# A change to a kernel

A Trainium2 kernel in Tile. Each change is traced through the code before it is run; then its result is given, and at the end why.

## The inputs

From the reference program:

~~~python
D_MODEL = 1024
BATCH = 1
SEQ = 512
DEPTH = 2
HEAD_DIM = 64
ROPE_DIMS = HEAD_DIM // 4
ROPE_THETA = 500000.0
Q_BLOCK = 128
CONV_W = 3
CONV_WIDTH = 512
DIFF_HEADS = 4
DIFF_V_DIM = 2 * HEAD_DIM
NSA_HEADS = 8
NSA_GROUPS = 2
NSA_HPG = NSA_HEADS // NSA_GROUPS
CMP_BLOCK = 32
CMP_STRIDE = 16
SEL_BLOCK = 64
SEL_TOPK = 16
N_LOCAL_SEL = 2
WINDOW = 512
PHI_HIDDEN = 128
BRANCH_WIDTH = 512
N_BRANCHES = 3
D_FF = 2816
ALPHA = (2 * DEPTH) ** 0.25
BETA = (8 * DEPTH) ** -0.25
LN_EPS = 1e-5
NEG = -1e30
BIG = 1e30
COL_SIZES = (CONV_WIDTH, CONV_WIDTH, CONV_WIDTH,
             DIFF_HEADS * 2 * HEAD_DIM, DIFF_HEADS * 2 * HEAD_DIM, DIFF_HEADS * DIFF_V_DIM,
             NSA_HEADS * HEAD_DIM, 6 * NSA_GROUPS * HEAD_DIM, N_BRANCHES * NSA_HEADS,
             N_BRANCHES * D_MODEL)
D_IN = sum(COL_SIZES)
SPLIT_POINTS = tuple(int(c) for c in np.cumsum(COL_SIZES)[:-1])
GRID_W = 64
CTX_LEN = 256
EPS = 1e-6
NEG_2 = -1e30
FOURIER_WIDTH = D_MODEL // 2
NA_KH = 8
def setup_inputs(seed=0):
    out = dict(first_inputs(seed))
    for name, value in second_inputs(seed + 1).items():
        if name != "x":
            out[name + "_2"] = value
    return out
def setup_inputs(seed=0):
    import zlib
    import numpy as np
    out = dict(_drawn_inputs(seed))
    spreads = {}
    factors = {'diff_lambda': 6.265,
     'diff_subln': 8.0,
     'nsa_cmp_pos': 7.435,
     'ffn_conv_b': 5.475,
     'ada_b_2': 2.976,
     'norm1_g_2': 8.0,
     'norm2_g_2': 6.324,
     'ev_q_norm_2': 8.0,
     'ev_k_norm_2': 8.0,
     'ev_sink_2': 8.0,
     'od_q_norm_2': 8.0,
     'od_k_norm_2': 8.0,
     'od_rel_bias_2': 25.041}
    for name, (base, spread) in spreads.items():
        noise = np.random.default_rng([zlib.crc32(name.encode()), seed]).standard_normal(out[name].shape)
        drawn = base * np.exp(spread * noise) if base else spread * noise
        out[name] = __import__('jax').numpy.asarray(drawn.astype(out[name].dtype))
    for name, factor in factors.items():
        out[name] = (out[name] * factor).astype(out[name].dtype)
    return out
~~~

## The kernel

This version passes the check below. Parts that the changes do not touch are left out, as marked.

~~~python
import math
from contextlib import ExitStack
import numpy as np
import concourse.bass as bass
import concourse.tile as tile
from concourse import mybir
F32 = mybir.dt.float32
F32R = mybir.dt.float32r
BF = mybir.dt.bfloat16
AF = mybir.ActivationFunctionType
OP = mybir.AluOpType
AX = mybir.AxisListType
D = 1024
SEQ = 512
NT = SEQ // 128
KT = D // 128
DEPTH = 2
# ... lines 18 to 21 left out
BIG = 3e38
FF = 2816
FFT = FF // 128
PARTS = ((0, 10), (10, 22))
PARTSX = ((0, 8), (8, 16), (16, 22))
PARTSC = ((0, 6), (6, 12), (12, 18), (18, 22))
WRAW = 4
# ... lines 29 to 43 stand in the diff
def raw(ap):
    return ap.bitcast(F32)
class Gen:
    def __init__(self, ctx, tc, t):
        self.nc, self.tc, self.t = tc.nc, tc, t
        p = lambda n, b, **k: ctx.enter_context(tc.tile_pool(name=n, bufs=b, **k))
        self.cp = p("consts", 1)
        self.wp = p("wraw", WRAW)
        self.hp = p("wsplit", WSPLIT)
        self.pp = p("psum", 4, space=bass.MemoryType.PSUM)
        self.dp = p("scratch", 1, space=bass.MemoryType.DRAM)
        self.fq, self.budget, self.todo = [], 0.0, None
        self.bg, self.credit, self.rate = None, 0.0, 0.0
        nc = self.nc
        self.ident = self.const("ident")
        self.mhalf = self.cp.tile([128, 1], F32, name="mhalf", tag="mhalf")
# ... lines 60 to 71 stand in the diff
        return self.tile("R", name, [128, 512], F32R)[:, :n]
    def half(self, new, name, n):
        if name in self.pending:
            return self.pending.pop(name)[:, 256:256 + n]
        self.pending[name] = s = new(name)
        return s[:, :n]
    def FH(self, name, n=256):
        return self.half(self.F, name, n)
    def RH(self, name, n=256):
        return self.half(self.R, name, n)
    def small(self, name, shape, dt=F32, bufs=3):
        return self.ph.tile(list(shape), dt, name=name, tag=name, bufs=bufs)
    def P(self, tag="A", name="ps"):
        return self.pp.tile([128, 512], F32, name=name, tag=tag)
    def const(self, name, dt=F32, pool=None):
        src = self.t["c_" + name]
        pool = pool or self.cp
        if dt is F32:
            b = pool.tile(list(src.shape), F32, name=name, tag=name)
            self.load(b, src)
            return b
        if name not in ("ident",):
            b = pool.tile(list(src.shape), F32, name=name, tag=name)
            self.load(b, src)
        else:
            b = self.ident
        o = pool.tile(list(src.shape), dt, name=name + "n", tag=name + "n")
        self.nc.vector.tensor_copy(o, b)
        return o
    def load(self, dst, src):
        return self.nc.sync.dma_start(dst, src)
    def later(self, gen):
        self.fq.append(gen)
    def fill(self, us):
        self.budget = min(self.budget + us, us)
        while self.budget > 0 and self.fq:
            try:
                self.budget -= next(self.fq[0])
            except StopIteration:
                self.fq.pop(0)
    def drain(self, gen=None):
        if gen is not None:
            for _ in gen:
                pass
# ... lines 116 to 121 stand in the diff
        r = self.wp.tile([128, 1024], F32, name="wr", tag="wr")[:, :n]
        self.load(r, src)
        if held:
            c = shape[2]
            h, l = ([self.R("w" + a, c) for _ in range(shape[1])] for a in "hl")
            for k in range(shape[1]):
# ... lines 128 to 130 left out
        h = self.hp.tile([128, 1024], F32R, name="wh", tag="wh")[:, :n]
        l = self.hp.tile([128, 1024], F32R, name="wl", tag="wl")[:, :n]
        nc.scalar.copy(h, r)
        nc.vector.tensor_sub(l, r, raw(h))
        if self.bg is not None:
            self.credit += self.rate
            while self.credit >= 1.0:
                self.credit -= 1.0
                next(self.bg, None)
        return tuple(a.rearrange("p (a b) -> p a b", b=shape[2]) for a in (h, l))
    def split(self, src, hi, lo, scale=None):
# ... lines 142 to 148 left out
    def split_r(self, src, name, scale=None):
        n = src.shape[-1]
        if n == 512:
            a, b = self.R(name + "h"), self.R(name + "l")
        else:
            t = self.R(name)
            a, b = t[:, :n], t[:, 256:256 + n]
        self.split(src, a, b, scale=scale)
        return a, b
    def mm3(self, out, lh, ll, rh, rl, start, stop):
        mm = self.nc.tensor.matmul
        mm(out, lh, rh, start=start, stop=False)
        mm(out, lh, rl, start=False, stop=False)
        mm(out, ll, rh, start=False, stop=stop)
    def gemm_a(self, src, op, kt, n=SEQ, tag="G"):
        h, l = self.weight(src, (128, kt, 128))
        ps = self.P(tag)[:, :n]
# ... lines 166 to 170 left out
    def gemms_a(self, srcs, op, n=SEQ, tag="G"):
        kt, hd = KT, HEAD
        ws = [self.weight(src, (128, kt, 128)) for src in srcs[:hd]]
        ps = [self.P(tag)[:, :n] for _ in range(hd)]
        for a in range(2):
            ts = slice(a * n // 2, (a + 1) * n // 2)
# ... lines 177 to 181 left out
        for src in srcs[hd:]:
            yield self.get(self.gemm_a(src, op, kt, n))
    def gemm_b(self, srcs, cols, op, nt, done, outer=1, tag="G", head=0, there=None):
        kt = sum(n for _, n in srcs)
        ps = [self.P(tag)[:, :cols] for _ in range(nt)]
        k0, held = 0, []
        def step(i, k, h, l):
            xh, xl = op(k)
            ts = slice(i * 128, i * 128 + 128)
# ... lines 191 to 201 left out
        for c, (src, n) in enumerate(srcs):
# ... lines 203 to 220 left out
    def pairs(self, w, toks, done, whole=False, tag="G"):
        nb = len(toks) // 2
        ps = [self.P(tag) for _ in range(nb)]
        ws = []
        for c in range(2):
# ... lines 226 to 230 left out
            for j, k in ([(j, k) for j in js for k in ks] if whole else [(j, k) for k in ks for j in js]):
                (s, i), (h, l) = toks[j], ws[k // 4]
                ts = slice(i * 128, i * 128 + 128)
# ... lines 234 to 244 left out
    def transposed(self, xn, st, i, perm=False, ab=None):
        nc = self.nc
        for hf in range(2):
# ... lines 248 to 267 left out
            else:
                ts = slice(i * 128, i * 128 + 128)
# ... lines 270 to 272 left out
        for hf in range(2):
# ... lines 274 to 277 left out
        e.tensor_scalar(out, src, scale, eps, op0=OP.mult, op1=OP.add)
        e.tensor_tensor(out, out, self.mhalf.to_broadcast(list(out.shape)), op=OP.pow)
# ... lines 280 to 296 left out
        for hf in range(2):
# ... lines 298 to 318 left out
    def heads_t(self, z, c, ident=None):
        ps = self.P()
        for i in range(len(z)):
            self.nc.tensor.transpose(ps[:, i * 128:i * 128 + 128], z[i][:, c:c + 128], ident or self.ident)
        return ps[:, :len(z) * 128]
    def stack(self, ps, e, key, scale=None):
# ... lines 325 to 328 left out
        new = self.R if n > 256 else self.RH
        def hi(dst):
            if scale is None:
                nc.scalar.copy(dst, ps[own])
            else:
                nc.scalar.activation(dst, ps[own], AF.Copy, scale=scale[own])
        def lo(dst, h):
            if scale is None:
                nc.vector.tensor_sub(dst, ps[own], raw(h))
            else:
                nc.vector.scalar_tensor_tensor(dst, ps[own], scale[own], raw(h), op0=OP.mult, op1=OP.subtract)
        a = new("stk", n)
        hi(a[lower])
        if not key:
            lo(a[upper], a[lower])
            return a
        hi(a[upper])
        b = self.low(n)
        lo(b[lower], a[lower])
# ... lines 348 to 354 stand in the diff
        self.turn[n] += 1
        return self.lows[n][(self.turn[n] - 1) % self.bufs["L"]]
    def scores(self, out, q, k, ks, stop=True):
        mm = self.nc.tensor.matmul
        mm(out, q, k[0][:, ks], start=True, stop=False)
        mm(out, q, k[1][:, ks], start=False, stop=stop)
    def new_e(self):
        a, b, c = self.F("ea"), self.F("eb"), self.FH("ec")
        return [a[:, 0:128], c, a[:, 128:512], b]
    def causal_exp(self, qa, k, sums, fill):
        nc = self.nc
        es = self.new_e()
        for i in (3, 2, 1, 0):
            n = 128 * (i + 1)
            ps = self.P()
            self.scores(ps[:, :n], qa[:, i * 128:i * 128 + 128], k, slice(0, n), False)
            nc.tensor.matmul(ps[:, n - 128:n], self.identb, self.cmask, start=False, stop=True)
            nm = self.small("nmax", [128, 1], bufs=6)
# ... lines 373 to 377 left out
    def causal_pt(self, es, fill):
        nc = self.nc
        hl, where = [], {}
        for b, blocks in enumerate(self.PB):
# ... lines 382 to 393 left out
    def fold(self, y, po, odd, view=None):
        nc = self.nc
        own, oth = (slice(0, 64), slice(64, 128))[::-1 if odd else 1]
        v = view or (lambda a: a)
        nc.scalar.copy(y[own], v(po[oth]))
        nc.vector.tensor_add(y[own], y[own], v(po[own]))
    def over_sums(self, y, rc, ident, view=None):
        n = rc.shape[1]
        rb = self.F("rb") if n == NT else self.FH("rb")
        self.nc.gpsimd.tensor_copy(rb.rearrange("p (a d) -> p a d", d=64),
                                   rc.rearrange("p i e -> p (i e)")[:, :, None].to_broadcast([128, 2 * n, 64]))
        ps = self.P()[:, :n * 128]
        for i in range(n):
            self.nc.tensor.transpose(ps[:, i * 128:i * 128 + 128], rb[:, i * 128:i * 128 + 128], ident)
        v = view or (lambda a: a)
        self.nc.vector.tensor_mul(y, y, v(ps))
    def scale_rows(self, e, f):
        self.nc.vector.tensor_scalar(e, e, f, None, op0=OP.mult)
    def mixer1(self, l, xs, xin, xout, first):
# ... lines 413 to 425 left out
        zc, vst = [None] * NT, [None] * NT
        zq = [None] * NT
# ... lines 428 to 448 left out
        ya, yb, yc = [], [], []
# ... lines 450 to 467 left out
        def branch(b, ys, first=False, last=False):
            if b == 0:
                ys = [self.split_r(y, "ya") for y in ys]
            for j in range(KT):
                if j % 2 == 0:
                    wh, wl = self.weight(t["w_branch"][l, b, j // 2], (128, 4, 256))
# ... lines 474 to 490 left out
        self.drain(diff_proj(0, zd, vd))
# ... lines 492 to 505 left out
        for h in range(4):
# ... lines 507 to 555 left out
            self.drain()
# ... lines 557 to 572 left out
                w = self.wp.tile([128, 1024], F32, name="wr", tag="wr")
# ... lines 574 to 586 left out
        ps = self.P()
        nc.tensor.matmul(ps[:, 0:64], w2[:, 0].rearrange("p a d -> p (a d)"), hid[0], start=True, stop=True)
        kc = self.small("kc", [128, 2, 2, 32], F32R, bufs=1)
# ... lines 590 to 647 left out
            def s1(h, m):
                kk = (ks, kw)[m]
                sums = self.small("nsum", [128, NT])
                es = self.causal_exp(qs[h], kk, sums, NF[0])
                nc.vector.reciprocal(sums, sums)
                nc.vector.tensor_mul(sums, sums, ga[:, :, g * 4 + h, 1 + m])
                return es, sums
            def s2(es, rc):
                for i in range(NT):
                    self.scale_rows(es[i], rc[:, i:i + 1])
                return self.causal_pt(es, NF[1])
# ... lines 659 to 684 left out
        self.drain()
        self.drain(branch(2, yc, last=True))
# ... lines 687 to 695 left out
        for hf in range(2):
# ... lines 697 to 704 left out
            self.drain(self.gemm_b([(t["w_o"][l, hf, c], 2) for c in range(4)], 512, lambda k: mg[k], NT, dn,
                                   outer=OUTER if hf else 1, tag="G" if hf else "A"))
        self.after_all()
    def ffn1(self, l, xin, parts, whole, mid=None):
# ... lines 709 to 720 left out
        for p, (f0, f1) in enumerate(parts):
# ... lines 722 to 725 left out
            for f in range(f0, f1):
                c2 = []
# ... lines 728 to 746 left out
            for hf in range(2):
# ... lines 748 to 758 left out
                if end and hf:
                    self.drain(self.bg)
                    self.bg = None
                self.drain(self.gemm_b([(t["ffn_w_down"][l, hf, f0 // 2 + c], 2) for c in range(nk // 2)], 512,
# ... lines 763 to 765 left out
    def ada(self, l):
        nc, t = self.nc, self.t
        cb = []
# ... lines 769 to 777 left out
        for m in range(48):
            w = self.small("adaw", [128, D], bufs=2)
            self.load(w, t["ada_w_2"][l, m])
            for s in range(2):
# ... lines 782 to 784 left out
                nc.vector.scalar_tensor_tensor(j, w, 1.0, cb[s], op0=OP.mult, op1=OP.mult,
                                               accum_out=acc[s][:, m:m + 1])
# ... lines 787 to 811 left out
        for hf in range(2):
# ... lines 813 to 819 left out
        self.nc.scalar.activation(j, x, AF.Square, scale=1 / 32, accum_out=ss[:, hf:hf + 1])
# ... lines 821 to 838 left out
    def normed(self, z, ps, n, scale=1.0, then=None, pool=False):
# ... lines 840 to 856 left out
    def after_all(self, then=None):
        f, self.todo = self.todo, then
        if f is not None:
            f()
    def rope2(self, z, i, nh, tab):
# ... lines 862 to 866 left out
        for b in range(2):
            for a in range(2):
                e.tensor_mul(t5[:, :, a, b], z5[:, :, a, 1 - b], s5[:, None, a, b].to_broadcast([128, nh, 16]))
        z3 = z.rearrange("p (h d) -> p h d", d=64)
        e.tensor_mul(z3, z3, tab[:, i, 0:1, :].to_broadcast([128, nh, 64]))
# ... lines 872 to 890 stand in the diff
                nc.tensor.transpose(ps[:, o * 128:o * 128 + 128], es[i][0][:, a * 128:a * 128 + 128], ident)
# ... lines 892 to 905 stand in the diff
        u = [[None] * nt for _ in range(2)]
        ux = [[self.xp.tile([128, nt, 512], F32R, name="xu", tag="X", bufs=4) for _ in range(2)]
              for _ in range(2)] if nt == NT else None
        for i in range(nt):
            for gp in range(2):
                ps = self.P("G")
                ts = slice(i * 128, i * 128 + 128)
                for g in range(2):
                    h, l = ff[gp * 2 + g]
                    self.mm3(ps[:, g * 256:g * 256 + 256], h[:, ts], l[:, ts], self.dftc[0], self.dftc[1], True, True)
# ... lines 916 to 918 left out
                else:
                    u[gp][i] = self.split_r(ps, "u")
                yield 2.0
        if not ux:
            ps = [self.P("G")[:, :n] for _ in range(4)]
            for cs in range(2):
                wh, wl = self.weight(dft[cs], (128, nt, n))
# ... lines 926 to 933 left out
        ps = [self.P("G") for _ in range(4)]
        hn, hk = n // 2, nt // 2
        for par in range(2):
            wh, wl = self.weight(dft[par], (128, 2 * hk, hn))
# ... lines 938 to 955 left out
    def gated(self, srcs, op, nt, x, hf, g, tag, outer, after):
        nc = self.nc
        def dn(i, ps):
            if x[i][hf] is None:
                x[i][hf] = self.F("x")
                self.load(x[i][hf], self.xd[i, :, hf])
            self.gate_add(x[i][hf], ps, g[hf])
            if after is not None:
                after(i, hf)
        yield from self.gemm_b(srcs, 512, op, nt, dn, outer=outer, tag=tag)
        if after is not None:
            self.after_all()
# ... lines 968 to 978 left out
    def swiglu(self, l, st, x, g, after, parts):
        nc, t = self.nc, self.t
        op = lambda k: (st.op(0, k), st.op(1, k))
        ctx = st.nt < NT
        for p, (f0, f1) in enumerate(parts):
# ... lines 984 to 996 left out
            last = p == len(parts) - 1
# ... lines 998 to 1022 left out
    def sinks(self):
        sink = self.small("sink", [128, 2, 8], bufs=1)
# ... lines 1025 to 1027 left out
    def even_q(self, st, tabs, zq):
        def done(i, ps):
            zq[i] = self.F("zq")
            self.normed(zq[i], ps, 8, 0.125, tabs and (lambda: self.rope2(zq[i], i, 8, tabs[0])))
# ... lines 1032 to 1035 left out
    def even_kv(self, sc, sx, tab):
        zk, vst = [], []
        def done(b, ps):
            z = self.FH("zk")
            p3 = ps.rearrange("p (a c) -> p a c", a=2)
            def then():
                for a in range(2):
                    self.rope2(z[:, a * 128:a * 128 + 128], b * 2 - 2 + a, 2, tab)
            self.normed(z, p3[:, :, 0:128], 4, 1.0, then if b else None)
            zk.extend((z[:, :128], z[:, 128:]))
            for a in range(2):
                v = self.RH("vst").rearrange("p (g a) -> p g a", g=2)
                self.split(p3[:, a, 128:256].rearrange("p (g d) -> p g d", g=2), v[:, :, 0:64], v[:, :, 64:128])
                vst.append(v)
        self.drain(self.pairs(self.t["ev_w_in_kv_2"], [(sc, i) for i in range(2)] + [(sx, i) for i in range(NT)],
# ... lines 1051 to 1068 left out
    def sink_sum(self, out, nm, sums, sink, h, n):
        nc = self.nc
        sk = self.small("wsk", [128, NT])[:, :n]
        nc.scalar.activation(sk, nm, AF.Exp, bias=sink[:, 0, h:h + 1])
        for s in sums:
            nc.vector.tensor_add(sk, sk, s)
        nc.vector.reciprocal(out, sk)
    def even(self, sc, sx, y):
        nc, t = self.nc, self.t
        gcol = self.small("gcol", [128, 2], bufs=1)
        self.load(gcol, t["ev_qkcol_2"])
        sink = self.sinks()
        tabs = self.gain_tabs()
        zqc, zq, catc, ff, fo = [], [], [None] * KT, ([], []), ([], [])
        self.drain(self.even_q(sc, None, zqc))
        zkc, zk, vc, vst = self.even_kv(sc, sx, tabs[1])
        fill = [self.even_q(sx, tabs, zq), self.even_f((sc, sx), ff), self.fourier(ff[0], 2, t["c_dft256"], fo[0]),
                self.fourier(ff[1], NT, t["c_dft512"], fo[1])]
        for g in fill:
# ... lines 1088 to 1094 stand in the diff
            nm = self.small("cxnm", [128, 2])
            nc.vector.tensor_reduce(nm, ps.rearrange("p (i k) -> p i k", i=2), axis=AX.X, op=OP.max, negate=True)
            nc.vector.tensor_tensor(nm, nm, sink[:, 1, h:h + 1].to_broadcast([128, 2]), op=OP.min)
            e = self.F("e")
            sm = self.small("cxsm", [128, 2])
# ... lines 1100 to 1142 stand in the diff
        self.drain(self.mix_out(0, 1, sc, y, catc, t["ev_w_out_2"]))
        self.drain()
        def rest():
            s2 = Stream(self, sc.pool, 2)
            yield from self.swiglu(0, sc, y, lambda: self.mod(0, 1, 5),
                                   lambda: self.normed_after(y, s2, (1, 1, 0)), PARTSC)
            out.append(s2)
        out = []
# ... lines 1151 to 1188 stand in the diff
            cat[k] = self.split_r(yx[:, k - 4] if k > 3 else fo[1][k], "cat")
        self.drain(self.mix_out(0, 0, sx, None, cat, t["ev_w_out_2"]))
        return out[0]
    def mix_out(self, l, s, st, x, cat, w):
        g = self.mod(l, s, 2)
        ss = [None] * st.nt
        st.new()
        order = (2, 3, 0, 1) if l == 0 else (0, 1, 2, 3)
        keep = x is not None
        x = x or [[self.F("x") for _ in range(2)] for _ in range(NT)]
        if not keep:
            for hf in range(2):
                for i in range(NT):
                    self.load(x[i][hf], self.xd[i, :, hf])
# ... lines 1203 to 1211 left out
        for hf in range(2):
# ... lines 1213 to 1215 left out
    def odd(self, sc, st):
        nc, t = self.nc, self.t
        gcol = self.small("gcol", [128, 2], bufs=1)
        self.load(gcol, t["od_qkcol_2"])
        nc.vector.tensor_scalar(gcol[:, 0:1], gcol[:, 0:1], -0.125, None, op0=OP.mult)
        cat = [None] * KT
        mbs = [self.small(f"nam{i}", [128, 3, 64, 8], bufs=1) for i in range(2)]
        for mb in mbs:
            nc.gpsimd.memset(mb[:, :, 32:], 0.0)
        def proj(gr, zq, zk, vx):
            toks = [(sc, i) for i in range(2)] + [(st, i) for i in range(NT)]
            def zdone(zs):
                def dn(b, ps):
                    z = self.F("z")
                    self.normed(z, ps, 8, pool=True)
                    zs.extend((z[:, :256], z[:, 256:]))
                return dn
            def vdone(b, ps):
                for a in range(2):
                    v = self.R("vs").rearrange("p (h a) -> p h a", h=4)
                    self.split(ps[:, a * 256:a * 256 + 256].rearrange("p (h d) -> p h d", h=4),
                               v[:, :, 0:64], v[:, :, 64:128])
                    vx.append(v)
            yield from self.pairs(t["od_w_in_k_2"][gr], toks, zdone(zk), gr == 0)
            yield from self.pairs(t["od_w_in_q_2"][gr], toks[2:], zdone(zq), gr == 0)
            yield from self.pairs(t["od_w_in_v_2"][gr], toks, vdone, gr == 0)
        w = t["od_w_out_2"]
        x = [[None] * 2 for _ in range(NT)]
# ... lines 1244 to 1261 stand in the diff
            self.after_all()
        def keep(i):
# ... lines 1264 to 1349 stand in the diff
        self.g, self.pool, self.nt, self.n = g, pool, nt, nt * 128
        self.new()
    def new(self):
        if self.nt == NT:
            self.xt = [[self.pool.tile([128, 4, SEQ], F32R, name="xq", tag="X", bufs=4) for _ in range(2)]
                       for _ in range(2)]
        else:
            self.xt = [self.pool.tile([128, KT, self.n], F32R, name="xq", tag="X", bufs=2) for _ in range(2)]
# ... lines 1358 to 1361 left out
def emit(ctx, tc, t):
    g = Gen(ctx, tc, t)
# ... lines 1364 to 1366 left out
    xp = g.xp = ctx.enter_context(tc.tile_pool(name="xt", bufs=4))
    sx = Stream(g, xp, NT)
    for l in range(DEPTH):
        with ExitStack() as c:
# ... lines 1371 to 1385 left out
            s2 = Stream(g, xp, NT)
# ... lines 1387 to 1396 left out
    def rows(n, nt, src):
        y = [[g.small(f"{n}{i}{h}", [128, 512], bufs=1) for h in range(2)] for i in range(nt)]
        for i in range(nt):
            for h in range(2):
                g.load(y[i][h], src[i, :, h])
        return y
    with ExitStack() as cc:
        x2 = cc.enter_context(tc.tile_pool(name="xc", bufs=2))
        with ExitStack() as c:
            g.phase(c, "ffn1", **FFN1B)
            sx, sc = Stream(g, xp, NT), Stream(g, x2, 2)
            def ctx_norm():
                for i in range(2):
                    y = [g.F("y") for _ in range(2)]
                    for h in range(2):
                        g.load(y[h], t["ctx_2"][i, :, h])
                    g.rms_mod(y, sc, i, (0, 1, 0))
            def after():
                return g.ln_rows("ln2", DEPTH - 1), lambda i, x: g.rms_mod(x, sx, i, (0, 0, 0))
            g.ffn1(DEPTH - 1, s2, PARTSX, after, ctx_norm)
        with ExitStack() as c:
            g.phase(c, "even", **EVEN)
# ... lines 1419 to 1425 stand in the diff
        with ExitStack() as c:
            g.phase(c, "effn", **FFN2)
            x = rows("x", NT, g.xd)
            s2 = Stream(g, xp, NT)
            def last():
                def keep(i):
                    for h in range(2):
                        g.load(g.xd[i, :, h], x[i][h])
                return g.normed_after(x, s2, (1, 0, 0), True, keep)
            g.drain(g.swiglu(0, sx, x, lambda: g.mod(0, 0, 5), last, PARTSX))
        with ExitStack() as c:
            g.phase(c, "odd", **ODD)
            g.rident = g.const("rident", pool=g.ph)
            g.namask = g.const("namask", pool=g.ph)
            g.odd(sc, s2)
    with ExitStack() as c:
        g.phase(c, "offn", **FFN2)
        x = rows("x", NT, g.xd)
        def last():
            def dn(i, hf):
                g.load(t["out"][i, :, hf], x[i][hf])
            return dn
        g.drain(g.swiglu(1, s2, x, lambda: g.mod(1, 0, 5), last, PARTSX))
# ... lines 1449 to 1455 left out
def const_arrays2():
# ... lines 1457 to 1466 left out
    for v, (q0, k0) in enumerate(((0, 0), (16, 8), (48, 32))):
        qc = q0 + 15 - q // 8
        c0 = np.clip(qc - 8, 0, 48)[:, None]
        kc = k0 + np.arange(32)[None]
# ... lines 1471 to 1504 left out
def form_a(w):
    L, K, M = w.shape
    return w.reshape(L, K // 128, 128, M // 128, 128).transpose(0, 3, 2, 1, 4).reshape(L, M // 128, 128, K)
def form_b(w, cols=512):
    L, K, N = w.shape
    return (w.reshape(L, K // 256, 2, 128, N // cols, cols).transpose(0, 4, 1, 3, 2, 5)
            .reshape(L, N // cols, K // 256, 128, 2 * cols))
def layout(inp):
    a = {k: np.asarray(v) for k, v in inp.items()}
    L = DEPTH
# ... lines 1515 to 1534 left out
    cb = a["ffn_conv_b"].reshape(L, 1, 2, FFT, 128)
# ... lines 1536 to 1586 left out
~~~

## The check

Each version is built for the chip and then run in the instruction-level simulator with its race detector on. The run must end, and the outputs must be finite and agree with the reference within bounds. A version can fail by a data race, a semaphore race, a deadlock, NaN or inf, wrong values, a read of memory that it has not written, or a refusal by the build. The simulator fills memory that was never written with NaN and refuses most reads of bytes that still belong to an earlier tile. Tile gives a tile its slot at its first write; tiles of one tag take their slots in the order in which the code first writes them, while other ready work may be reordered; a deadlock over slots is found when the kernel is built. The race detector takes semaphore waits and drains, with what follows from them, as order. Queue order serves between TensorE's matmuls and transposes, except in the row-tile case below; on another engine it does not order a compute instruction's write after an earlier compute instruction's read, whatever the distance. It also counts as data races, when nothing orders them, two engines on one PSUM bank and 32-partition quadrant, reads included; two matmuls from different row tiles of one tiling mode into one bank and quadrant; and two Pool instructions in which different Q7 cores both read or both write the same 16 partitions, the cores being counted from each operand's start partition. A wait on an engine's compute instruction covers its earlier compute instructions. Most reads of SBUF or PSUM bytes last written under another tensor's name are refused, padding included.

## Change 1, to the kernel above

~~~diff
--- before.py
+++ after.py
@@ -29,15 +29,16 @@
 WSPLIT = 3
 OUTER = 4
 HEAD = 3
+PAD = 16
 BG = (0.85, -6.0)
 DF = (1.3, 4.0, 1.3, 1.0)
 NF = (1.6, 1.2, 1.2)
-EF = (1.3, 1.3, 1.3)
-OF = (0.85, 0.85, 0.85)
+EF = 1.3
+OF = (1.05, 0.55)
 MIX1 = dict(F=26, R=28, L=4)
 FFN1 = dict(F=18, R=34)
 FFN1B = dict(F=17, R=28)
-CF = (2.0, 3.0)
+CF = 2.5
 EVEN = dict(F=21, R=25, L=2)
 FFN2 = dict(F=18, R=30)
 ODD = dict(F=18, R=23, L=4)
@@ -60,12 +61,15 @@
         nc.vector.memset(self.mhalf, -0.5)
         self.ones = self.cp.tile([128, 1], F32, name="ones", tag="ones")
         nc.vector.memset(self.ones, 1.0)
+        self.pad = self.cp.tile([128, PAD], F32, name="pad", tag="pad")
+        nc.gpsimd.memset(self.pad, 0.0)
     def phase(self, ctx, name, **bufs):
         self.bufs, self.pending = bufs, {}
+        self.sp = ctx.enter_context(self.tc.tile_pool(name=name + "s", bufs=1))
         self.ph = ctx.enter_context(self.tc.tile_pool(name=name, bufs=1))
         self.lows, self.turn = {}, {}
     def tile(self, tag, name, shape, dt=F32):
-        return self.ph.tile(list(shape), dt, name=name, tag=tag, bufs=self.bufs[tag])
+        return self.sp.tile(list(shape), dt, name=name, tag=tag, bufs=self.bufs[tag])
     def F(self, name, n=512):
         return self.tile("F", name, [128, 512])[:, :n]
     def R(self, name, n=512):
@@ -116,6 +120,16 @@
             return
         while self.fq:
             self.drain(self.fq.pop(0))
+    def weave(self, gens, us):
+        gens = [g for g in gens if g is not None]
+        while gens:
+            for g in list(gens):
+                try:
+                    next(g)
+                except StopIteration:
+                    gens.remove(g)
+                else:
+                    self.fill(us)
     def weight(self, src, shape, held=False):
         nc = self.nc
         n = int(np.prod(shape[1:]))
@@ -348,7 +362,8 @@
         return a, b
     def low(self, n):
         if n not in self.lows:
-            self.lows[n] = [self.small(f"low{n}_{i}", [128, n], F32R, bufs=1) for i in range(self.bufs["L"])]
+            self.lows[n] = [self.sp.tile([128, n], F32R, name=f"low{n}_{i}", tag=f"low{n}_{i}", bufs=1)
+                            for i in range(self.bufs["L"])]
             self.turn[n] = 0
             for t in self.lows[n]:
                 self.nc.gpsimd.memset(raw(t[64:128]), 0.0)
@@ -872,19 +887,21 @@
         e.tensor_add(z, z, t)
     WB = tuple(tuple(range(max(0, i - 1), min(NT, i + 2))) for i in range(NT))
     WP = (((0, 0), (0, 1), (3, 2), (3, 3)), ((1, 0), (1, 1), (1, 2)), ((2, 1), (2, 2), (2, 3)))
-    def window_av(self, es, ident, fill, vst, vctx):
+    def window_av(self, es, ident, vst, vctx, done):
         nc = self.nc
         po = self.P()
-        hl, where = [], {}
-        for cb in range(2):
+        last = None
+        def ctx(cb):
             p = self.P()
             for i in range(NT):
                 nc.tensor.transpose(p[:, i * 128:i * 128 + 128], es[i][1][:, cb * 128:cb * 128 + 128], ident)
             ph = self.split_r(p, "pt")
-            self.fill(fill)
-            for a in range(2):
-                nc.tensor.matmul(po, vctx[cb], ph[a], start=(cb == 0 and a == 0), stop=False)
-        for b, blocks in enumerate(self.WP):
+            def av():
+                for a in range(2):
+                    nc.tensor.matmul(po, vctx[cb], ph[a], start=(cb == 0 and a == 0), stop=False)
+            return av
+        def window(b):
+            blocks = self.WP[b]
             ps = self.P()
             for o, (kb, i) in enumerate(blocks):
                 a = self.WB[i].index(kb)
@@ -892,14 +909,23 @@
             n = 128 * len(blocks)
             h, l = self.R("pth", n), self.R("ptl", n)
             self.split(ps[:, :n], h, l)
-            self.fill(fill)
-            for kb in sorted({k for k, _ in blocks}):
-                qs = [i for k, i in blocks if k == kb]
-                o = blocks.index((kb, qs[0])) * 128
-                for a, p in enumerate((h, l)):
-                    nc.tensor.matmul(po[:, qs[0] * 128:qs[-1] * 128 + 128], vst[kb], p[:, o:o + len(qs) * 128],
-                                     start=False, stop=(b == 2 and a == 1))
-        return po
+            def av():
+                for kb in sorted({k for k, _ in blocks}):
+                    qs = [i for k, i in blocks if k == kb]
+                    o = blocks.index((kb, qs[0])) * 128
+                    for a, p in enumerate((h, l)):
+                        nc.tensor.matmul(po[:, qs[0] * 128:qs[-1] * 128 + 128], vst[kb], p[:, o:o + len(qs) * 128],
+                                         start=False, stop=(b == 2 and a == 1))
+            return av
+        for make, b in ((ctx, 0), (ctx, 1), (window, 0), (window, 1), (window, 2)):
+            av = make(b)
+            if last is not None:
+                last()
+            last = av
+            yield
+        last()
+        done(po)
+        yield
     def fourier(self, ff, nt, dft, out):
         nc = self.nc
         n = nt * 128
@@ -1088,7 +1114,7 @@
             self.later(g)
         kt_ = self.heads_t(zkc, 0)
         kc = [self.stack(kt_, g, True, gcol[:, 1:2]) for g in range(2)]
-        def c1(h, qs, rc):
+        def c1(h, qs, rc, es):
             ps = self.P()
             for i in range(2):
                 self.scores(ps[:, i * 256:i * 256 + 256], qs[:, i * 128:i * 128 + 128], kc[h // 4], slice(0, 256))
@@ -1100,43 +1126,44 @@
             for i in range(2):
                 nc.scalar.activation(e[:, i * 256:i * 256 + 256], ps[:, i * 256:i * 256 + 256], AF.Exp,
                                      bias=nm[:, i:i + 1], accum_out=sm[:, i:i + 1])
+            es.append(e)
             self.sink_sum(rc[:, :, h % 2], nm, [sm], sink, h, 2)
-            self.fill(CF[0])
-            return e
-        def c2(h, e, ya):
+            yield
+        def c2(h, es, ya):
+            e = es[0]
             ps = self.P()
             for cb in range(2):
                 for i in range(2):
                     nc.tensor.transpose(ps[:, cb * 256 + i * 128:cb * 256 + i * 128 + 128],
                                         e[:, i * 256 + cb * 128:i * 256 + cb * 128 + 128], self.ident)
             ph, pl = self.split_r(ps, "pt")
-            self.fill(CF[1])
+            yield
             po = self.P()[:, :256]
             for cb in range(2):
                 for a, p_ in enumerate((ph, pl)):
                     nc.tensor.matmul(po, vc[cb][:, h // 4], p_[:, cb * 256:cb * 256 + 256],
                                      start=cb == 0 and a == 0, stop=cb == 1 and a == 1)
             self.fold(ya, po, h % 2)
-        def heads(z, scale, new, s1, s2, cat):
-            qs, ya, rc, prev = {}, {}, {}, None
+        def heads(z, scale, new, s1, s2, cat, us):
+            qs, ya, rc, es = {}, {}, {}, {}
             for h in range(9):
+                j = h // 2
                 if h < 8:
                     if h % 2 == 0:
                         qt = self.heads_t(z, h * 64)
                         for e in range(2):
                             qs[h + e] = self.stack(qt, e, False, scale)
-                        ya[h // 2] = new(h // 2)
-                        rc[h // 2] = self.small(f"rcp{len(z)}", [128, len(z), 2])
-                    es = s1(h, qs[h], rc[h // 2])
-                if prev is not None:
-                    j = (h - 1) // 2
-                    s2(h - 1, prev, ya[j])
-                    if h % 2 == 0:
-                        self.over_sums(ya[j], rc[j], self.ident)
-                        if cat is not None:
-                            cat[4 + j] = self.split_r(ya[j], "cat")
-                prev = es
-        heads(zqc, gcol[:, 0:1], lambda j: self.FH("ya"), c1, c2, catc)
+                        ya[j] = new(j)
+                        rc[j] = self.small(f"rcp{len(z)}", [128, len(z), 2])
+                    es[h] = []
+                self.weave([s2(h - 1, es.pop(h - 1), ya[(h - 1) // 2]) if h else None,
+                            s1(h, qs[h], rc[j], es[h]) if h < 8 else None], us)
+                if h and h % 2 == 0:
+                    j -= 1
+                    self.over_sums(ya[j], rc[j], self.ident)
+                    if cat is not None:
+                        cat[4 + j] = self.split_r(ya[j], "cat")
+        heads(zqc, gcol[:, 0:1], lambda j: self.FH("ya"), c1, c2, catc, CF)
         for g in fill[:3]:
             self.drain(g)
         catc[0:4] = fo[0]
@@ -1151,38 +1178,48 @@
         self.later(rest())
         kt_ = self.heads_t(zk, 0)
         kx = [self.stack(kt_, g, True) for g in range(2)]
-        def s1(h, qs, rc):
+        def s1(h, qs, rc, es):
             g = h // 4
-            es, nms = [], self.small("wnm", [128, NT, 4])
+            nms = self.small("wnm", [128, NT, 4])
             sums = self.small("wsum", [128, NT, 2])
             nc.vector.tensor_copy(nms[:, :, 2], sink[:, 1, h:h + 1].to_broadcast([128, NT]))
+            nc.gpsimd.memset(sums, 0.0)
             for i in range(NT):
                 ql = qs[:, i * 128:i * 128 + 128]
                 k0, n = self.WB[i][0] * 128, len(self.WB[i]) * 128
-                pw, pc = self.P(), self.P()
+                one = n == 256
+                pw = self.P()
+                pc = pw[:, 256:512] if one else self.P()[:, :256]
                 self.scores(pw[:, :n], ql, kx[g], slice(k0, k0 + n), False)
                 if i > 0:
                     nc.tensor.matmul(pw[:, :128], self.identb, self.wmask, start=False, stop=i == NT - 1)
                 if i < NT - 1:
                     nc.tensor.matmul(pw[:, n - 128:n], self.identb, self.cmask, start=False, stop=True)
-                self.scores(pc[:, :256], ql, kc[g], slice(0, 256))
-                nc.vector.tensor_reduce(nms[:, i, 0:1], pw[:, :n], axis=AX.X, op=OP.max, negate=True)
-                nc.vector.tensor_reduce(nms[:, i, 1:2], pc[:, :256], axis=AX.X, op=OP.max, negate=True)
-                nc.vector.tensor_reduce(nms[:, i, 3:4], nms[:, i, 0:3], axis=AX.X, op=OP.min)
-                ew, ec = self.F("ew", n), self.FH("ec")
-                nc.scalar.activation(ew, pw[:, :n], AF.Exp, bias=nms[:, i, 3:4], accum_out=sums[:, i, 0:1])
-                nc.scalar.activation(ec, pc[:, :256], AF.Exp, bias=nms[:, i, 3:4], accum_out=sums[:, i, 1:2])
-                es.append((ew, ec))
-                self.fill(EF[0])
-            self.sink_sum(rc[:, :, h % 2], nms[:, :, 3], [sums[:, :, 0], sums[:, :, 1]], sink, h, NT)
-            return es
+                self.scores(pc, ql, kc[g], slice(0, 256))
+                nm = nms[:, i, 3:4]
+                if one:
+                    nc.vector.tensor_reduce(nms[:, i, 0:1], pw, axis=AX.X, op=OP.max, negate=True)
+                    nc.vector.tensor_tensor(nm, nms[:, i, 0:1], nms[:, i, 2:3], op=OP.min)
+                    e = self.F("ew")
+                    nc.scalar.activation(e, pw, AF.Exp, bias=nm, accum_out=sums[:, i, 0:1])
+                    es.append((e[:, :256], e[:, 256:]))
+                else:
+                    nc.vector.tensor_reduce(nms[:, i, 0:1], pw[:, :n], axis=AX.X, op=OP.max, negate=True)
+                    nc.vector.tensor_reduce(nms[:, i, 1:2], pc, axis=AX.X, op=OP.max, negate=True)
+                    nc.vector.tensor_reduce(nm, nms[:, i, 0:3], axis=AX.X, op=OP.min)
+                    ew, ec = self.F("ew", n), self.FH("ec")
+                    nc.scalar.activation(ew, pw[:, :n], AF.Exp, bias=nm, accum_out=sums[:, i, 0:1])
+                    nc.scalar.activation(ec, pc, AF.Exp, bias=nm, accum_out=sums[:, i, 1:2])
+                    es.append((ew, ec))
+                if i == NT - 1:
+                    self.sink_sum(rc[:, :, h % 2], nms[:, :, 3], [sums[:, :, 0], sums[:, :, 1]], sink, h, NT)
+                yield
         def s2(h, es, ya):
             g = h // 4
-            po = self.window_av(es, self.ident, EF[1], [v[:, g] for v in vst], [v[:, g] for v in vc])
-            self.fold(ya, po, h % 2)
-            self.fill(EF[2])
+            return self.window_av(es, self.ident, [v[:, g] for v in vst], [v[:, g] for v in vc],
+                                  lambda po: self.fold(ya, po, h % 2))
         yx = self.xp.tile([128, 4, SEQ], F32, name="yx", tag="X", bufs=4)
-        heads(zq, None, lambda j: yx[:, j], s1, s2, None)
+        heads(zq, None, lambda j: yx[:, j], s1, s2, None, EF)
         self.drain()
         cat = [None] * KT
         for k in (4, 5, 6, 7, 0, 1, 2, 3):
@@ -1244,18 +1281,20 @@
         def out_part():
             g.extend(self.mod(1, 0, 2))
             for hf in range(2):
-                yield from self.gated([(w[hf, c], 2) for c in range(3)], lambda k: cat[k], NT, x, hf, g, "G", 1, None)
-            ws.extend(self.weight(w[hf, 3], (128, 2, 512)) for hf in range(2))
+                yield from self.gated([(w[hf, c], 2) for c in range(2)], lambda k: cat[k], NT, x, hf, g, "G", 1, None)
+            for hf in range(2):
+                ws.append([self.weight(w[hf, 2], (128, 2, 512), True), self.weight(w[hf, 3], (128, 2, 512))])
         def out_end():
             st.new()
             after = self.normed_after(x, st, (1, 0, 1), False, keep)
             for i in range(NT):
                 for hf in range(2):
                     ps = self.P("G")
-                    for kk in range(2):
-                        ts = slice(i * 128, i * 128 + 128)
-                        self.mm3(ps, cat[6 + kk][0][:, ts], cat[6 + kk][1][:, ts], ws[hf][0][:, kk], ws[hf][1][:, kk],
-                                 kk == 0, kk == 1)
+                    ts = slice(i * 128, i * 128 + 128)
+                    (h2, l2), (h3, l3) = ws[hf]
+                    for k, (wh, wl) in enumerate(((h2[0], l2[0]), (h2[1], l2[1]), (h3[:, 0], l3[:, 0]),
+                                                  (h3[:, 1], l3[:, 1]))):
+                        self.mm3(ps, cat[4 + k][0][:, ts], cat[4 + k][1][:, ts], wh, wl, k == 0, k == 3)
                         yield 0.65
                     self.gate_add(x[i][hf], ps, g[hf])
                     after(i, hf)
@@ -1264,86 +1303,82 @@
             for hf in range(2):
                 self.load(self.xd[i, :, hf], x[i][hf])
         g, ws = [], []
+        def stacks(zq, zk, hp):
+            qt = self.heads_t(zq, hp * 128, self.rident)
+            q2 = [self.stack(qt, e, False, gcol[:, 0:1]) for e in range(2)]
+            kt_ = self.heads_t(zk[2:], hp * 128)
+            k2 = [self.stack(kt_, e, True, gcol[:, 1:2]) for e in range(2)]
+            kt_ = self.heads_t(zk[:2], hp * 128)
+            c2 = [self.stack(kt_, e, True, gcol[:, 1:2]) for e in range(2)]
+            return [(q2[e], k2[e], c2[e]) for e in range(2)]
+        def s1(h, stk, rc, es):
+            qs, kx, kc = stk
+            bias = self.small("nab", [128, 3, 256], bufs=2)
+            src = t["od_rel_bias_2"][h]
+            for v in range(3):
+                self.load(bias[:, v, :249], bass.AP(tensor=src.tensor, offset=src.offset + (16, 8, 0)[v],
+                                                    ap=[[1, 16], [31, 8], [1, 249]]))
+            mb = mbs[h % 2]
+            nc.gpsimd.tensor_sub(mb[:, :, 0:31], self.namask[:, :, 0:31],
+                                 bias[:, :, 0:248].rearrange("p v (r c) -> p v c r", c=31))
+            nc.gpsimd.tensor_sub(mb[:, :, 31], self.namask[:, :, 31], bias[:, :, 31:249:31])
+            sums = self.small("osum", [128, NT, 2])
+            nc.gpsimd.memset(sums, 0.0)
+            for i in range(NT):
+                ql = qs[:, i * 128:i * 128 + 128]
+                k0 = (0, 64, 192, 256)[i]
+                ps = self.P()
+                self.scores(ps[:, :256], ql, kx, slice(k0, k0 + 256))
+                self.scores(ps[:, 256:], ql, kc, slice(0, 256))
+                nm = self.small("onm", [128, 1], bufs=6)
+                nc.vector.tensor_tensor_reduce(out=ps, in0=ps, in1=mb[:, (0, 1, 1, 2)[i]].rearrange("p c r -> p (c r)"),
+                                               op0=OP.add, op1=OP.min, scale=1.0, scalar=BIG, accum_out=nm)
+                if i in (0, 3):
+                    e = self.F("ew")
+                    nc.scalar.activation(e, ps, AF.Exp, bias=nm, scale=-1.0, accum_out=sums[:, i, 0:1])
+                    es.append((e[:, :256], e[:, 256:]))
+                else:
+                    ew, ec = self.F("ew", 384), self.FH("ec")
+                    nc.gpsimd.memset(ew[:, 0:64], 0.0)
+                    nc.gpsimd.memset(ew[:, 320:384], 0.0)
+                    nc.scalar.activation(ew[:, 64:320], ps[:, :256], AF.Exp, bias=nm, scale=-1.0,
+                                         accum_out=sums[:, i, 0:1])
+                    nc.scalar.activation(ec, ps[:, 256:], AF.Exp, bias=nm, scale=-1.0,
+                                         accum_out=sums[:, i, 1:2])
+                    es.append((ew, ec))
+                if i == NT - 1:
+                    nc.vector.tensor_add(sums[:, :, 0], sums[:, :, 0], sums[:, :, 1])
+                    nc.vector.reciprocal(rc[:, :, h % 2], sums[:, :, 0])
+                yield
+        def s2(h, es, vx, y):
+            hl = h % 4
+            return self.window_av(es, self.rident, [v[:, hl] for v in vx[2:]], [v[:, hl] for v in vx[:2]],
+                                  lambda po: self.fold(y.rearrange("p (r c) -> p r c", r=8), po, h % 2,
+                                                       lambda a: a.rearrange("p (c r) -> p r c", r=8)))
         new = lambda: ([], [], [])
         nxt = new()
         self.drain(proj(0, *nxt))
-        for gr in range(4):
-            zq, zk, vx = nxt
-            nxt = new()
-            self.later(proj(gr + 1, *nxt) if gr < 3 else out_part())
-            st_ = {}
-            def stacks(hp):
-                qt = self.heads_t(zq, hp * 128, self.rident)
-                q2 = [self.stack(qt, e, False, gcol[:, 0:1]) for e in range(2)]
-                kt_ = self.heads_t(zk[2:], hp * 128)
-                k2 = [self.stack(kt_, e, True, gcol[:, 1:2]) for e in range(2)]
-                kt_ = self.heads_t(zk[:2], hp * 128)
-                c2 = [self.stack(kt_, e, True, gcol[:, 1:2]) for e in range(2)]
-                for e in range(2):
-                    st_[hp * 2 + e] = q2[e], k2[e], c2[e]
-            def s1(hl, rc):
-                h = gr * 4 + hl
-                qs, kx, kc = st_[hl]
-                bias = self.small("nab", [128, 3, 256], bufs=2)
-                src = t["od_rel_bias_2"][h]
-                for v in range(3):
-                    self.load(bias[:, v, :249], bass.AP(tensor=src.tensor, offset=src.offset + (16, 8, 0)[v],
-                                                        ap=[[1, 16], [31, 8], [1, 249]]))
-                mb = mbs[hl % 2]
-                nc.gpsimd.tensor_sub(mb[:, :, 0:31], self.namask[:, :, 0:31],
-                                     bias[:, :, 0:248].rearrange("p v (r c) -> p v c r", c=31))
-                nc.gpsimd.tensor_sub(mb[:, :, 31], self.namask[:, :, 31], bias[:, :, 31:249:31])
-                es = []
-                sums = self.small("osum", [128, NT, 2])
-                nc.gpsimd.memset(sums, 0.0)
-                for i in range(NT):
-                    ql = qs[:, i * 128:i * 128 + 128]
-                    k0 = (0, 64, 192, 256)[i]
-                    ps = self.P()
-                    self.scores(ps[:, :256], ql, kx, slice(k0, k0 + 256))
-                    self.scores(ps[:, 256:], ql, kc, slice(0, 256))
-                    nm = self.small("onm", [128, 1], bufs=6)
-                    nc.vector.tensor_tensor_reduce(out=ps, in0=ps, in1=mb[:, (0, 1, 1, 2)[i]].rearrange("p c r -> p (c r)"),
-                                                   op0=OP.add, op1=OP.min, scale=1.0, scalar=BIG, accum_out=nm)
-                    if i in (0, 3):
-                        e = self.F("ew")
-                        nc.scalar.activation(e, ps, AF.Exp, bias=nm, scale=-1.0, accum_out=sums[:, i, 0:1])
-                        es.append((e[:, :256], e[:, 256:]))
-                    else:
-                        ew, ec = self.F("ew", 384), self.FH("ec")
-                        nc.gpsimd.memset(ew[:, 0:64], 0.0)
-                        nc.gpsimd.memset(ew[:, 320:384], 0.0)
-                        nc.scalar.activation(ew[:, 64:320], ps[:, :256], AF.Exp, bias=nm, scale=-1.0,
-                                             accum_out=sums[:, i, 0:1])
-                        nc.scalar.activation(ec, ps[:, 256:], AF.Exp, bias=nm, scale=-1.0,
-                                             accum_out=sums[:, i, 1:2])
-                        es.append((ew, ec))
-                    self.fill(OF[0])
-                nc.vector.tensor_add(sums[:, :, 0], sums[:, :, 0], sums[:, :, 1])
-                nc.vector.reciprocal(rc[:, :, hl % 2], sums[:, :, 0])
-                return es
-            def s2(hl, es, y):
-                po = self.window_av(es, self.rident, OF[1], [v[:, hl] for v in vx[2:]], [v[:, hl] for v in vx[:2]])
-                self.fold(y.rearrange("p (r c) -> p r c", r=8), po, hl % 2,
-                          lambda a: a.rearrange("p (c r) -> p r c", r=8))
-                self.fill(OF[2])
-            y, rc, prev = {}, {}, None
-            for hl in range(5):
-                if hl < 4:
-                    if hl % 2 == 0:
-                        stacks(hl // 2)
-                        y[hl // 2] = self.F("ya")
-                        rc[hl // 2] = self.small("orc", [128, NT, 2])
-                    es = s1(hl, rc[hl // 2])
-                if prev is not None:
-                    j = (hl - 1) // 2
-                    s2(hl - 1, prev, y[j])
-                    if hl % 2 == 0:
-                        self.over_sums(y[j].rearrange("p (r c) -> p r c", r=8), rc[j], self.rident,
-                                       lambda a: a.rearrange("p (c r) -> p r c", r=8))
-                        cat[gr * 2 + j] = self.split_r(y[j], "cat")
-                prev = es
-            self.drain()
+        stk, y, rc, es, vs = {}, {}, {}, {}, {}
+        for h in range(17):
+            gr, hl = divmod(h, 4)
+            if h < 16:
+                if hl == 0:
+                    self.drain()
+                    (zq, zk, vx), nxt = nxt, new()
+                    self.later(proj(gr + 1, *nxt) if gr < 3 else out_part())
+                if h % 2 == 0:
+                    stk[h], stk[h + 1] = stacks(zq, zk, hl // 2)
+                    y[h // 2] = self.F("ya")
+                    rc[h // 2] = self.small("orc", [128, NT, 2])
+                es[h], vs[h] = [], vx
+            self.weave([s2(h - 1, es.pop(h - 1), vs.pop(h - 1), y[(h - 1) // 2]) if h else None,
+                        s1(h, stk.pop(h), rc[h // 2], es[h]) if h < 16 else None], OF[gr == 3])
+            if h and h % 2 == 0:
+                j = h // 2 - 1
+                self.over_sums(y[j].rearrange("p (r c) -> p r c", r=8), rc[j], self.rident,
+                               lambda a: a.rearrange("p (c r) -> p r c", r=8))
+                cat[j] = self.split_r(y[j], "cat")
+        self.drain()
         self.drain(out_end())
 class Stream:
     def __init__(self, g, pool, nt):
@@ -1419,7 +1454,8 @@
             y = rows("y", 2, t["ctx_2"])
             g.rope2t = g.const("rope2t", pool=g.ph)
             g.wmask = g.const("wmask", BF, pool=g.ph)
-            w = g.const("dftc", pool=g.ph)
+            w = g.F("dftc", 256)
+            g.load(w, t["c_dftc"])
             g.dftc = [g.small(f"dftc{i}", [128, 256], F32R, bufs=1) for i in range(2)]
             g.split(w, *g.dftc)
             sc = g.even(sc, sx, y)
~~~

### Trace

1. The hunks in order.
- Constants: `PAD = 16`; `EF`, `CF` become scalars, `OF` a pair.
- `__init__`: new SBUF tile `pad` [128,16], one GpSimd memset.
- `phase`/`tile`/`low`: tags F, R and the low tiles move to a new pool `sp`.
- `weave`: round-robins generators, with `fill` after each yield.
- `window_av`: a generator; each `av` is issued one stage late; PSUM tag A, R tag.
- `c1`, `c2`: generators; in `heads`, s2(h-1) woven with s1(h).
- even `s1`: for n == 256, `pc` shares the bank of `pw`; GpSimd memset of `sums`; one Exp over 512 columns.
- `out_part`/`out_end`: `gated` covers 2 chunks; chunk 2 is loaded `held`; four mm3 steps over `cat[4..7]`.
- odd: one loop of 17 trips; `drain` moves to hl == 0.
- emit: the `dftc` source becomes an F tile.

2. `pad` is written by one memset and no printed line reads it. Growth is 64 B a partition. The `dftc` move saves about 1 KiB in the even phase. `w` is written by `g.load`, read by `g.split`, and its F slot then frees. The pool split moves the same tags with the same bufs.

3. Shared bank in even `s1`. `WB` = (0,1), (0,1,2), (1,2,3), (2,3), so `one` holds for i = 0 and 3. Does the `start=True` of `scores(pc...)` damage the window group? The Trainium skill, "PSUM — Partial Sum Buffer", states that a first matmul clears written-bits over the bank in the quadrants it writes, not data, and that two groups open at once in one bank and quadrant cannot both begin with such a matmul. For i=0: scores into 0:256, cmask into 128:256 with stop, then `pc` starts at 256:512. For i=3: scores, wmask into 0:128 with `stop=i == NT - 1`, then `pc`. No matmul touches 0:256 after `pc` starts, so the window data survives. All writes are full-height TensorE matmuls in queue order.

4. Values for `one`. The negated max over all 512 columns, min with `nms[:, i, 2]`, equals the old three-way min. `nms[:, i, 1]` stays unwritten and is not read: `nms[:, i, 0:3]` sits in the else branch. `sums[:, i, 1]` is zero from `nc.gpsimd.memset(sums, 0.0)`, an SBUF target, legal on GpSimd. `sink_sum` reads `nms[:, :, 3]` at i == 3, after all four writes. `es` gets two 256-wide halves; `WB[i].index(kb)` is at most 1 there.

5. PSUM tag A, 4 banks, even weave for h ≥ 1. First-write order, with tile() calls ignored:
- round 1: p(ctx0), pw0.
- round 2: p(ctx1), then av0 first writes `po`, then pw1, pc1. p(ctx0) is freed by its split, pw0 by its Exp; live at most p(ctx1), po, pw1, pc1 = 4.
- round 3: ps(win0) takes the bank of p(ctx1), whose split needs nothing later; pw2, pc2 wait for the Exps of round 2.
- round 4: ps(win1), pw3. Round 5: ps(win2); s1 ends. Round 6: last av, `fold`.
Only `po` lives long. Every other A tile is released by readers written right behind it, so no cycle forms. Odd uses one `ps` a round, fewer. In `c2` the `ps` is split before `po` is written.

6. Accumulation into `po`. The `av` order stays ctx0, ctx1, win0, win1, win2; `start` is on cb == 0, a == 0 over all 512 columns. Matmuls of s1 and of fillers go to other tiles, hence other banks. The closures bind `ph`, `h`, `l`, `b` per call. `done(po)` follows `last()`.

7. `heads` indices. h=0: `prev` absent, s1(0). h=2: new `ya[1]`, weave s2(1, ya[0]) with s1(2, rc[1]), then j = 0 for `over_sums`. h=8: j = 4, no s1, s2(7, ya[3]), j = 3. `c1` appends `es[0]` during weave h, a full trip before `c2` reads it. `c2` folds on its second `next`, which ends in StopIteration. `rc` has bufs 3 with two live. Even `s2` returns the generator, so `weave` can step it.

8. Odd loop, order of `cat` against `out_part`. `out_part` is queued at h=12 before the weave; `cat[5]` is set only after that weave. `gated` now reads `cat[0..3]`, set at h = 2, 4, 6, 8. The held loads read no `cat`. `out_end` reads `cat[4..7]` after the last `drain`; `cat[7]` is set at h=16, j = 7. Chunk 2 pairs with k-tiles 4, 5 and chunk 3 with 6, 7, matching `h2[0], h2[1], h3[:,0], h3[:,1]`. The held return value is on lines left out. At h=4 `vs.pop(3)` holds group 0's `vx`. At h=16 gr = 4, `OF[False]` is used.

9. R tag in odd, 23 slots. Trip h=4 before the weave: `cat[0]` 2, `vx` of group 0 six, `vx` of group 1 six (drained), `stacks` 2 + 2 + 1 = 5, plus q-stack of nothing older: 19. Weave adds two stages of ph/pl, 4: 23 when both are live. The earlier pair is released by `av` issued just after the next split; it needs exactly that fourth slot pair. Trip h=8: `cat[0..2]` 6, two `vx` sets 12, stacks 5: 23 before the weave.

10. Following h=8. Were the older stacks free? stk[6], stk[7] were read by s1(7), already written, so they release. Live with readers written later: `cat` 6 (read from h=12), `vx` group 1 six (s2(7), whose first `av` comes in round 2), `vx` group 2 six, new stacks 5. The stack count: `stack` takes `a = new("stk", n)`; n is set on left-out lines, and `heads_t` gives 512 for q and k, 256 for context. So q2 two R, k2 two R, c2 two RH halves in one R. `proj` makes `toks` of 6, three pairs, two `v` each: six R. Sum 6+6+6+5 = 23.

11. Round 1 at h=8: `split_r(p, "pt")` needs two more R slots. Which of the 23 can release first? Tiles of one tag are first written in code order, but readers may be reordered. s1(8) reads qs, kx, kc of head 8 only, three tiles of which the c2 tile is shared with head 9; q2[0] and k2[0] release once all four trips of s1(8) run. Those trips need A banks first written after p(ctx0): the `ps` of trip i=0 gets one, then p(ctx1), then `po`, whose first write needs `ph` of ctx0. The `ps` of trips i=1..3 follow `po` in tag order, so they cannot be written. q2[0] never releases, `ph` never gets a slot. This corrects the margin of step 9: h=4 leaves four free slots, h=8 none.

12. Check against the passing code: at gr=3 it held `cat` 12, one `vx` set 6, stacks 5 = 23, then needed pt slots, but there s1 ran wholly first and freed q2[0], k2[0]. So 23 fitted there, and the count agrees with the constant. At h=12 the new code holds `cat` 10, `vx` 12, stacks 5 = 27, over 23 before any pt tile, with those tiles' last readers all in or behind the weave.

13. Even R, 25 slots: vst 3, kc 1, kx 2, q 2 to 4, pt 4, plus filler tiles on left-out lines; no total can be formed.

14. Weighing. Values, banks and first reads close in steps 3 to 8. The R demand in odd reaches 25 at h=8 and 27 at h=12 against `ODD` R=23, unchanged by the diff, on every schedule. The forecast is a slot deadlock found at build.

Verdict before the run: it deadlocks (chance of passing: 10 in 100).

### Result

The version deadlocked.

~~~text
DeadlockException: Deadlock detected!
Tile osum_28365 (needed by I-28366, InstMemset from kernel.py::1326) is waiting for a slot of tag 'osum' (without tag= or offset=, a tile's tag is its name) of pool 'odd' (bufs=3); all of that tag's slots are held by osum_27613, osum_27838, osum_28119.
Tile nab_28637 (needed by I-28638, InstDMACopy from kernel.py::106) is waiting for a slot of tag 'nab' (without tag= or offset=, a tile's tag is its name) of pool 'odd' (bufs=2); all of that tag's slots are held by nab_28113, nab_28359.
Tile pth_27585 (needed by I-27587, InstTensorCopy from kernel.py::158) is waiting for a slot of tag 'R' of pool 'odds' (bufs=23); all of that tag's slots are held by cath_26193, cath_26778, cath_27308, catl_26194, catl_26779, catl_27309, stk_27548, stk_27551, stk_27559, stk_27563, stk_27570, vs_26494, vs_26497, vs_26500, vs_26503, vs_26506, vs_26509, vs_27525, vs_27528, vs_27531, vs_27534, vs_27537, vs_27540.
Tile ps_27963 (needed by I-27976, InstMatmult from kernel.py::174) is waiting for a slot of tag 'G' of pool 'psum' (bufs=4); all of that tag's slots are held by ps_27589, ps_27590, ps_27591, ps_27962.
Tile wh_28407 (needed by I-28409, InstTensorCopy from kernel.py::147) is waiting for a slot of tag 'wh' (without tag= or offset=, a tile's tag is its name) of pool 'wsplit' (bufs=3); all of that tag's slots are held by wh_27966, wh_28103, wh_28242.
Tile wr_29109 (needed by I-29110, InstDMACopy from kernel.py::106) is waiting for a slot of tag 'wr' (without tag= or offset=, a tile's tag is its name) of pool 'wraw' (bufs=4); all of that tag's slots are held by wr_28405, wr_28628, wr_28759, wr_28936.
If the tiles on a line above must be live at the same time, raise bufs= for their tag or give some of them another tag.
  line 1619, in kernel: with tile.TileContext(nc) as tc, ExitStack() as ctx:
~~~

## Trying a fix

Steps 10, 11 and 12 found it: `pth_27585` finds the 23 R slots of pool `odds` held by six `cat`, five `stk` and twelve `vs` tiles. A repair must keep two `vx` sets from meeting one weave, and, if h=14 stays woven, spare R slots there; `sc`'s storage is idle by then.

~~~diff
--- before.py
+++ after.py
@@ -35,5 +35,5 @@
 NF = (1.6, 1.2, 1.2)
 EF = 1.3
-OF = (1.05, 0.55)
+OF = (0.85, 0.55)
 MIX1 = dict(F=26, R=28, L=4)
 FFN1 = dict(F=18, R=34)
@@ -1360,9 +1360,26 @@
         self.drain(proj(0, *nxt))
         stk, y, rc, es, vs = {}, {}, {}, {}, {}
+        ex = []
+        def finish(j):
+            self.over_sums(y[j].rearrange("p (r c) -> p r c", r=8), rc[j], self.rident,
+                           lambda a: a.rearrange("p (c r) -> p r c", r=8))
+            if j < 5:
+                cat[j] = self.split_r(y[j], "cat")
+                return
+            if not ex:
+                ex.extend(sc.pool.tile([128, 4, SEQ], F32R, name="cx", tag="X", bufs=2) for _ in range(2))
+            cat[j] = tuple(c[:, j - 5] for c in ex)
+            self.split(y[j], *cat[j])
         for h in range(17):
             gr, hl = divmod(h, 4)
+            prev = s2(h - 1, es.pop(h - 1), vs.pop(h - 1), y[(h - 1) // 2]) if h else None
+            if hl == 0:
+                self.weave([prev], OF[h > 12])
+                prev = None
+                self.drain()
+                if h:
+                    finish(h // 2 - 1)
             if h < 16:
                 if hl == 0:
-                    self.drain()
                     (zq, zk, vx), nxt = nxt, new()
                     self.later(proj(gr + 1, *nxt) if gr < 3 else out_part())
@@ -1372,11 +1389,7 @@
                     rc[h // 2] = self.small("orc", [128, NT, 2])
                 es[h], vs[h] = [], vx
-            self.weave([s2(h - 1, es.pop(h - 1), vs.pop(h - 1), y[(h - 1) // 2]) if h else None,
-                        s1(h, stk.pop(h), rc[h // 2], es[h]) if h < 16 else None], OF[gr == 3])
-            if h and h % 2 == 0:
-                j = h // 2 - 1
-                self.over_sums(y[j].rearrange("p (r c) -> p r c", r=8), rc[j], self.rident,
-                               lambda a: a.rearrange("p (c r) -> p r c", r=8))
-                cat[j] = self.split_r(y[j], "cat")
+            self.weave([prev, s1(h, stk.pop(h), rc[h // 2], es[h]) if h < 16 else None], OF[gr == 3])
+            if hl == 2:
+                finish(h // 2 - 1)
         self.drain()
         self.drain(out_end())
~~~

Old `vx` readers now precede the drain and new stacks. At h=10 R is 8 + 6 + 5, plus 4 pt tiles: 23. At h=14, with `cat[5]` in the freed context tiles, it is 10 + 6 + 5 + 2 = 23. `OF[0]` at 0.85 restores the filler amount spent before the boundary. Risks are filler tiles whose costs stand on left-out lines, F slots for `x`, and races that the deadlock hid. Chance of passing: 66 in 100.

The patched version passed the check.

The run confirms that the patched version builds and passes the check; it was not run on a chip. The patch cures the fault but gives up the weave at h=4, 8 and 12. The cause's "must keep two `vx` sets from meeting one weave" is too strong: at h=4 the two sets and four pt tiles fit 23 slots, so separating only h=8 and 12 is another place, which was not run. `OF[0]` and the context storage are not proven alone. The try's counts for h=10 and h=14 leave out R tiles of the filler, whose timing rests on left-out costs; the pass is consistent with them.

## Why change 1 failed

The rule comes from the check: a tile needs a free slot of its tag at its first write, and a tag's tiles are first written in code order. So a holder frees nothing if its last reader waits, directly or through another tag, for the refused tile. Before the change, each group's last `s2` ended before the next `stacks`, and `s1` was written wholly before the `s2` beside it.

On a chip. The build stops while the instructions are being ordered, so no program exists and nothing reaches a chip.

The trace in hindsight. The forecast was right. Steps 10 and 11 decided it. Step 9's "that fourth slot pair" is false: it is the second pair, four slots in all. Nor is it needed for the release: the first `av` needs only its own pair and the bank of `po`, so one pair can serve both stages. Step 5's "so no cycle forms" does not carry to odd, where the cycle at h=8 runs through tags R and A. Step 10 names `s1(7)` as the reader of `stk[6]`; the q and k stacks of `stk[6]` are read by `s1(6)`, and they release all the same. Step 10 rested on the left-out `n` of `stack`; the five stk holders agree with its count. Step 8 rested on the left-out held return, and the pass is consistent with it. Step 12's 27 tiles at h=12 do not arise in the patched version, where `s2(11)` ends before `stacks` and `cat[5]` lies in the context storage. Step 13's doubt about even R is settled: no wait in the message names that pool, and the patched version builds with EVEN unchanged.

To carry over. When a change delays a consumer past a group boundary or interleaves it with the next producer, count the live tiles of each pool tag at every boundary trip against bufs. Where the count reaches bufs, check whether any holder's last reader can run without the next slot.
